# A change to a kernel

A Trainium2 kernel in raw Bass. Each change is traced through the code before it is run; then its result is given, and at the end why.

## The inputs

From the reference program:

~~~python
D_MODEL = 1024
BATCH = 1
SEQ = 128
DEPTH = 2
DEC_BATCH = 1
DEC_SEQ = 256
PAST_LEN = 128
GRID_W = 64
MIX_W = 512
HG_HEADS = 4
HG_DK = 128
HG_DV = MIX_W // HG_HEADS
HG_CHUNK = 16
ML_HEADS = 4
ML_DK = 128
ML_DV = MIX_W // ML_HEADS
ML_CHUNK = 64
MB_HEADS = 8
MB_HEADDIM = MIX_W // MB_HEADS
MB_DINNER = MIX_W
MB_GROUPS = 2
MB_DSTATE = 64
MB_CONV = 3
MB_XBC = MB_DINNER + 2 * MB_GROUPS * MB_DSTATE
MB_CHUNK = 64
D_FF = 2816
N_BRANCH = 3
N_MOD = 9
ALPHA = (2 * DEPTH) ** 0.25
BETA = (8 * DEPTH) ** -0.25
LN_EPS = 1e-5
RMS_EPS = 1e-6
IN_SIZES = (HG_HEADS * HG_DK, HG_HEADS * HG_DV, HG_HEADS * HG_DV, 2 * HG_HEADS * HG_DK,
            ML_HEADS * ML_DK, ML_HEADS * ML_DK, ML_HEADS * ML_DV, ML_HEADS * ML_DV, 2 * ML_HEADS, 2 * ML_HEADS,
            MB_DINNER, MB_XBC, 2 * MB_HEADS, N_BRANCH * D_MODEL)
D_IN = sum(IN_SIZES)
kernel_name = 'hybrid_diffusion_prefix_trunk'
~~~

The reference program's inputs, by name, type and shape:

~~~text
x_prompt: float32 [1, 128, 1024]
x_sample: float32 [1, 256, 1024]
state_hgrn: float32 [1, 2, 2, 4, 128, 128]
state_mlstm_C: float32 [1, 2, 2, 4, 128, 128]
state_mlstm_n: float32 [1, 2, 2, 4, 128]
state_mlstm_m: float32 [1, 2, 2, 4]
state_ssd: float32 [1, 2, 2, 8, 64, 64]
c: float32 [1, 1024]
c_ctx: float32 [1024]
w_mod: float32 [2, 1024, 9216]
b_mod: float32 [2, 9216]
ln_g: float32 [2, 3, 1024]
ln_b: float32 [2, 3, 1024]
ffn_w_gu: float32 [2, 2, 1024, 5632]
ffn_w_down: float32 [2, 2, 2816, 1024]
w_in: float32 [2, 1024, 8992]
hg_lb: float32 [2, 2, 512]
hg_norm_g: float32 [2, 512]
ml_gate_b: float32 [2, 2, 2, 4]
ml_norm_g: float32 [2, 512]
mb_conv_w: float32 [2, 3, 768]
mb_conv_b: float32 [2, 768]
mb_dt_bias: float32 [2, 2, 8]
mb_a_log: float32 [2, 2, 8]
mb_d: float32 [2, 8]
mb_norm_g: float32 [2, 512]
w_branch: float32 [2, 3, 512, 1024]
w_out: float32 [2, 1024, 1024]
~~~

## The kernel

This version passes the check below. Parts that the changes do not touch are left out, as marked.

~~~python
import math
from contextlib import ExitStack
import numpy as np
import concourse.bass as bass
from concourse import mybir
F32 = mybir.dt.float32
F32R = mybir.dt.float32r
U8 = mybir.dt.uint8
ALU = mybir.AluOpType
ACT = mybir.ActivationFunctionType
AX = mybir.AxisListType
P = 128
D = 1024
L = 2
NC_TOK, NL_TOK = 128, 256
T = NC_TOK + NL_TOK
# ... lines 17 to 27 left out
C1 = P + 1
# ... lines 29 to 43 left out
NM = 4
# ... lines 45 to 47 left out
def row_units():
    made, n = [], 0
    for l in range(L):
# ... lines 51 to 62 left out
        for (phase, at_, unit), u in zip(plan, ROW_BLOCKS[l]):
            made.append((n, l, phase, at_, unit, u))
            n += 1
    return made
# ... lines 67 to 70 left out
def sequence(l):
    first = parts_of("gu", 0, 4)
    gap, rest = mods(0), parts_of("gu", 4, U_GU)
    return {
# ... lines 75 to 80 left out
        "ml": [(n, b, 0) for n, b in (("xbc", 0), ("bg", 2), ("xbc", 1), ("bg", 3), ("xbc", 2), ("bg", 4),
                                      ("xbc", 3), ("bg", 5), ("xbc", 4), ("xbc", 5))],
        "nm": parts_of("mz", 0, 1),
# ... lines 84 to 89 left out
SLOTS = {"hg": (10, 8) + (19,) * 7 + (8,) * 3, "n0": (40, 40, 10, 6), "ml": (1,) * 8, "nm": (4, 1, 1), "si": (1,) * 6,
# ... lines 91 to 107 left out
PAR, _n = {}, 0
for _name, _w in (("bmod", 72), ("ln", 48), ("normg", 12), ("convw", 18), ("convb", 6), ("row", 4),
                  ("mbd", 8)):
# ... lines 111 to 117 stand in the diff
         "md_hi": 24, "md_lo": 24, "md_t": 24, "ml_cu": 8, "ml_h": 8, "ml_i2": 8, "ml_it": 8, "ml_iw": 8,
         "ml_kw": 8, "nm_ms": 3, "nm_out": 9, "nm_sd": 3, "nm_sq": 9, "nm_tr": 9, "nm_y": 9, "post": 24, "pr_bc": 24,
         "pr_e": 24, "pr_n": 24, "pr_qk": 6, "pr_s": 24, "pr_x": 24, "resid": 24, "row_a": 6, "row_d": 4, "row_p": 1,
# ... lines 121 to 124 left out
def build(nc, ins, outs):
    ctx = ExitStack()
    with ctx:
# ... lines 128 to 139 left out
        h_hi = sb("h_hi", [P, KC, T], F32R)
        h_lo = sb("h_lo", [P, KC, T], F32R)
# ... lines 142 to 164 left out
        convh = sb("convh", [P, 24])
# ... lines 166 to 169 left out
        def region(start, *parts):
            made = []
# ... lines 172 to 181 left out
        made, e9 = region(e0, *[(f"mrow{i}", [P, D]) for i in range(NM)], ("cnd", [P, 2, D]), ("mprod", [P, D]))
# ... lines 183 to 211 left out
        (kw0, kw1, tmpa, tmpb, den, cs, mkt, hout), xs0 = region(
            es, ("kw0", [P, 2, P]), ("kw1", [P, 2, P]), ("tmpa", [P, NT, C1]), ("tmpb", [P, NT, C1]),
            ("den", [P, 2, NT]), ("cs", [P, 2, NH, C1]), ("mkt", [P, NT, MIX]), ("hout", [P, NT, MIX]))
# ... lines 215 to 218 left out
        pt, pr, st, kw, co = (pt0, pt1), (pr0, pr1, pr2), (st0, st1), (kw0, kw1), (co0, co1)
        (cbuf0, cbuf1), e6 = region(mz0, ("cbuf0", [P, T]), ("cbuf1", [P, T]))
        assert e6 <= mz0 + 6144
        cbuf = (cbuf0, cbuf1)
# ... lines 223 to 228 left out
        (y_hi, y_lo, zt0, zt1), e8 = region(
            mix0 + 6144 + GB * T * 4, ("y_hi", [P, 3, NH, T], F32R), ("y_lo", [P, 3, NH, T], F32R),
            ("zt0", [P, 2, T]), ("zt1", [P, 2, T]))
# ... lines 232 to 248 left out
        banks8 = ctx.enter_context(nc.psum_tensor("ps", [P, 8, 512], F32))
        ps = [banks8[:, i, :] for i in range(8)]
# ... lines 251 to 254 left out
        w_split = sem("w_split")
# ... lines 256 to 269 left out
        per_layer, now = [], {"l": 0, "p": None}
        def signal(owner, name):
            made_ = sem(name)
            per_layer.append((made_, name))
            return made_
        def passed(signal_):
            return now["l"] * next(TOTAL.get(n, 0) for s_, n in per_layer if s_ is signal_)
# ... lines 277 to 281 left out
        act_done = signal("dve", "act_done")
# ... lines 283 to 298 left out
        post = signal("dve", "post")
# ... lines 300 to 321 left out
        pr_x = signal("dve", "pr_x")
# ... lines 323 to 333 left out
        sd_p = signal("pe", "sd_p")
        sd_o = signal("dve", "sd_o")
        sd_y = signal("dve", "sd_y")
# ... lines 337 to 342 stand in the diff
        start_v = sem("start_v")
        co_stored = [sem(f"co_stored{i}") for i in range(2)]
        STORES = 6
        ROW_W, ROW_T, ROW_TA = 3, 4, 5
        POST_CV, POST_MZ = 15, 21
# ... lines 348 to 359 left out
            def done(self):
                self.eng.wait_ge(self.sem, self.off + self.n)
        UF1, UD1, UM = 0, U_GU + 4, U_F1
        BANKS = {"gu": (0, 1, 2, 3), "gr": (0, 1), "hf": (2, 3, 0, 1), "hq": (2, 3, 0, 1), "mq": (1, 0), "mk": (1, 0), "xbc": (0, 0, 0, 0, 0, 1)}
        WIDE = {"hi": (4, 5, 6), "hg": (7, 2, 3), "mv": (1, 2, 3), "mo": (1, 2, 3), "mz": (6, 4, 0)}
        GATE_BANKS = {"n0": (0, 1), "ml": (1,), "si": (0, 1), "sp": (1, 3), "n2": (0, 1, 5)}
        TURN_BANKS = ((4, 5, 6), (2, 3, 2), (2, 3, 2))
        OUT_BANKS = (4, 5, 0, 1, 0, 1, 0, 1)
        COST = {"fm": 42, "tm": 42, "mod": 10, "turn": 5}
        def kind_of(name):
            return "tm" if name in TM else name if name in ("mod", "turn") else "fm"
        def banks_of(phase, name, b):
            if name in WIDE:
                return WIDE[name]
# ... lines 374 to 377 left out
        class Plan:
# ... lines 379 to 385 left out
            def number(self, l):
                self.made, self.order, self.parts, at_unit = {}, [], {}, 0
                for phase, seq in self.seq.items():
# ... lines 389 to 392 left out
                    for name, b, m in seq:
                        kind = kind_of(name)
                        if m == 0:
                            self.made[name, b] = (kind, (name, b), [], banks_of(phase, name, b))
                        item = self.made[name, b]
# ... lines 398 to 407 left out
                self.made["mod", 2][2][3] = self.UF2 + 7
                self.first_evac, n = {}, 0
                for item in self.order:
                    if item[1][0] != "xbc":
# ... lines 412 to 414 left out
            def items(self, *names):
                return [it for it in self.order if it[1][0] in names]
            def emptied(self, item, bank):
                what = item[1]
                if what[0] == "xbc":
# ... lines 420 to 467 left out
        def my():
            return now["p"]
# ... lines 470 to 475 left out
        def unit_done(eng, l, k):
            eng.wait_ge(w_used, glob(l, k + (1 + NSET)))
# ... lines 478 to 542 left out
        def _(pool):
            def low(s, w):
                nc.gpsimd.tensor_tensor(wlo[s][:, 0:w], raw[s][:, 0:w], whi[s][:, 0:w].bitcast(F32),
                                        ALU.subtract).then_inc(w_split, 1)
# ... lines 547 to 559 left out
        def _(pe):
# ... lines 561 to 585 left out
            def first_units(l, u0, made):
                for c in range(KC):
                    pe.wait_ge(md_lo, made + c + 1 + passed(md_lo))
# ... lines 589 to 634 left out
            def ffn(l, j, u0):
# ... lines 636 to 657 left out
                def down(i, k):
                    b, third = (k - first) // KTHIRDS, (k - first) % KTHIRDS
                    unit_split(pe, l, i(1) + k)
                    pe.wait_ge(act_done, NF * j + min(NF, KC * (third + 1)) + passed(act_done))
# ... lines 662 to 815 left out
            def spread(r, rr, bank, read):
                if read > 0:
                    pe.wait_ge(pr_x, read + passed(pr_x))
                row = picked[:, rr // 32, rr % 32:rr % 32 + 1].to_broadcast([P, P])
                mm(ps[bank][:, 0:T], row, x5_hi[:, :], start=True, stop=False)
                mm(ps[bank][:, 0:T], row, x5_lo[:, :], start=False, stop=True).then_inc(pr_bc, 1)
            def mlstm(l):
# ... lines 823 to 827 left out
                def decay(r):
                    spread(r, 32 * (r % 2) + r // 2, 2, r)
                def second(r):
# ... lines 831 to 833 left out
                    mm(ps[6 + r % 2][:, C1:2 * C1], mq[:, h, t2 * P:(t2 + 1) * P], cs[:, d, h, :], start=True,
# ... lines 835 to 839 left out
                for r in range(8):
# ... lines 841 to 851 left out
                    for t in range(NT):
                        last = mm(ps[4 + r % 2][:, t * C1:(t + 1) * C1], st[r % 2][:, t * P:(t + 1) * P],
                                  va[:, t, h, :], start=True, stop=True)
                    last.then_inc(pr_n, 1)
# ... lines 856 to 861 stand in the diff
                    mm(it[:, C1:2 * C1], kw[r % 2][:, 0, :], va[:, 0, h, :], start=True, stop=True)
                    mm(it[:, 2 * C1:3 * C1], kw[r % 2][:, 1, :], va[:, t1, h, :], start=True, stop=True)
                    mm(it[:, 0:C1], mq[:, h, t1 * P:(t1 + 1) * P], cs[:, d, h, :], start=True,
                           stop=True).then_inc(ml_it, 1)
                second(7)
            def ssd(l):
                pe.wait_ge(post, POST_CV + 6 + passed(post))
                clear("nm", 6)
# ... lines 870 to 907 left out
                def group(g):
                    if g:
                        pe.wait_ge(pr_s, 8 + 8 * g + passed(pr_s))
                    gp = slice(64 * g, 64 * g + 64)
                    for t in range(NT):
                        c = slice(t * P, (t + 1) * P)
                        last = mm(ps[2][:, c], xs[gp, 4, c], xs[gp, 5, c], start=True, stop=True)
                    last.then_inc(pr_qk, 1)
                def decay(r):
                    spread(8 + r, 64 + 32 * (r % 2) + r // 2, 0, 8 + r)
                clear("si", 0)
                decay(0)
                inter(1, 1, 6)
                pe.wait_ge(sd_o, 7 + passed(sd_o))
                group(0)
                decay(1)
# ... lines 924 to 939 left out
            def branches(l):
                n = 0
                for mblk in range(4):
                    for c in range(3):
                        if mblk == 0:
                            pe.wait_ge(br_y, c + 1 + passed(br_y))
                        u = UM + my().U_IN + 3 * mblk + c
# ... lines 947 to 950 left out
                        if n >= 2:
                            pe.wait_ge(br_z, n - 1 + passed(br_z))
# ... lines 953 to 962 left out
            def out_proj(l):
                u0 = UM + my().U_IN + U_BR
                for c in range(KC):
                    pe.wait_ge(br_hi, c + 1 + passed(br_hi))
# ... lines 967 to 1019 left out
        def _(act):
            af = nc.scalar.activation
            step = Steps(act, act_step)
            def round_unit(turn_, s, w=UW):
                act.wait_ge(raw_loaded[s], (turn_ + 1) * 16)
                act.copy(whi[s][:, 0:w], raw[s][:, 0:w]).then_inc(w_hi, 1)
# ... lines 1026 to 1037 left out
            af(cond_t[:, :, :], cond[:, :, :], ACT.Tanh, scale=0.5).then_inc(ready, 1)
            act.wait_ge(ready, 4)
            af(lb_w[:, 0:2, :], lb_w[:, 0:2, :], ACT.Exp).then_inc(ready, 1)
            for m in range(AHEAD):
                round_unit(0, m)
            def first_row(g):
# ... lines 1044 to 1046 left out
                act.copy(modrows[g % 2][0:4, :], ps[g % 2][0:4, :]).then_inc(rows0_out, 1)
# ... lines 1048 to 1053 left out
            def modulated(j, n, scale, bias):
                if n >= 2:
                    act.wait_ge(md_lo, KC * j + n - 1 + passed(md_lo))
                for gi, (a, b) in enumerate(GROUPS):
                    last = af(ht[n % 2][:, a:b], x[:, n, a:b], ACT.Identity, bias=bias[:, n, gi:gi + 1],
                              scale=scale[:, n, gi:gi + 1])
                last.then_inc(md_t, 1)
                act.wait_ge(md_t, KC * j + n + 1 + passed(md_t))
                act.copy(h_hi[:, n, :], ht[n % 2][:, :]).then_inc(md_hi, 1)
            def squared(j, n):
# ... lines 1064 to 1066 left out
                af(sq[n % 2][:, :], x[:, n, :], ACT.Square).then_inc(ln_sq, 1)
            def layer_norm(l, j):
# ... lines 1069 to 1075 left out
                af(std[:, 6:9], std[:, 6:9], ACT.Sqrt, scale=ALPHA ** 2, bias=eps[:, 0:1]).then_inc(ln_std, 1)
# ... lines 1077 to 1085 left out
                for n in range(KC):
                    last = af(x[:, n, :], x[:, n, :], ACT.Identity, bias=pars[now["l"]][:, lnp + 8 + n:lnp + 9 + n],
                              scale=pars[now["l"]][:, lnp + n:lnp + n + 1])
# ... lines 1089 to 1092 left out
            def conditioned(n, first, turn_):
# ... lines 1094 to 1096 left out
                for i in range(2):
                    af(banks8[:, 4 + 2 * i:6 + 2 * i, :].rearrange("p a b -> p (a b)"), cnd[:, i, :], ACT.Tanh,
                       scale=0.5).then_inc(cnd_t, 1)
            def ffn(l, j, u0):
                def gate_up(i, k, m, gate):
# ... lines 1102 to 1104 left out
                    if m % 2:
                        unit_done(act, l, i(1) + gate)
                        act.wait_ge(gated, i(2) + (m // 2 + NF * j + 1) + passed(gated))
                        af(tb[jj][:, :], ps[2 * jj][:, 0:T], ACT.Tanh, scale=0.5).then_inc(gate_t, 1)
                if j == 0:
                    for item, part, ends in my().parts["f1"]:
                        what, b = item[1]
                        if what == "gu":
                            gate_up(lambda n: 0, item[2][0], b, my().made["gu", b // 2 * 2][2][0])
# ... lines 1114 to 1141 left out
            def project_out(l, item, body):
# ... lines 1143 to 1145 left out
                else:
                    unit_done(act, l, units[-1])
                    if kind == "mod" and what[1] + passed(turned):
                        act.wait_ge(turned, what[1] + passed(turned))
# ... lines 1150 to 1155 stand in the diff
                if slot and held:
                    late_out(l, phase, slot - 1)
                for item, part, ends in my().FILL[phase, slot]:
# ... lines 1159 to 1167 left out
            def tmp_free(buf_user):
                if buf_user > 0:
                    act.wait_ge(post, buf_user + passed(post))
            def normed(l, b, src, groups, width, phase):
                lnp = PAR["normg"] + 4 * b
                dst = (y_hg, y_ml, y_mb)[b]
                def turned_out(t):
                    act.wait_ge(nm_tr, b * NT + t + 1 + passed(nm_tr))
                    for g in range(NH):
                        last = af(dst[:, g, t * P:(t + 1) * P], ps[TURN_BANKS[b][t]][:, g * P:(g + 1) * P], ACT.Copy,
                                  scale=pars[now["l"]][:, lnp + g:lnp + g + 1])
                    last.then_inc(nm_out, 1)
                flat = dst[:, :, :].rearrange("p a b -> p (a b)")
                lead = [it[2][part] for slot in range(2) for it, part, _ in my().FILL[phase, slot] if it[0] != "turn"][:3 if b == 0 else 4]
# ... lines 1182 to 1186 left out
                for t in range(NT):
# ... lines 1188 to 1193 left out
                    af(flat[:, t * MIX:(t + 1) * MIX], src(t), ACT.Square).then_inc(nm_sq, 1)
# ... lines 1195 to 1199 left out
                af(nsm[:, 1, 0:n], nsm[:, 0, 0:n], ACT.Sqrt, scale=1.0 / width, bias=eps[:, 1:2]).then_inc(nm_sd, 1)
                if b == 0:
                    fill_out(l, phase, 0, lead)
                if b == 1:
                    af(eps[:, 2 + l:3 + l], eps[:, 1:2], ACT.Tanh)
# ... lines 1205 to 1213 left out
            def branch_in(b, yb):
                act.wait_ge(nm_out, (b + 1) * NT + passed(nm_out))
                act.copy(y_hi[:, b, :, :], yb[:, :, :]).then_inc(br_a, 1)
            def keys_out(t):
                act.wait_ge(tr_pe, 4 + t + 1 + passed(tr_pe))
                act.copy(mkt[:, t, :], ps[(7, 3)[t % 2]][:, :]).then_inc(tr_act, 1)
# ... lines 1220 to 1246 left out
            def hgrn(l):
                for slot in range(len(SLOTS["hg"])):
# ... lines 1249 to 1251 left out
                    if 0 <= j < len(LEVELS):
# ... lines 1253 to 1255 left out
                        else:
                            act.wait_ge(post, 8 + passed(post))
                            act.wait_ge(hg_m, NT + passed(hg_m))
                        act.copy(y_hg[:, :, :].rearrange("p g t -> p (g t)").rearrange(
# ... lines 1260 to 1265 left out
            def rows_begun():
                act.wait_ge(row_d, 1 + passed(row_d))
                af(r_e[:, :], r_w[:, :], ACT.Abs).then_inc(row_a, 1)
                act.wait_ge(row_a, 1 + passed(row_a))
                af(r_e[:, :], r_e[:, :], ACT.Exp, scale=-1.0).then_inc(row_a, 1)
                af(coef[:, :], pars[now["l"]][:, PAR["row"] + 1:PAR["row"] + 2], ACT.Exp).then_inc(row_a, 1)
            def rows_log():
                act.wait_ge(row_d, 2 + passed(row_d))
                af(r_u[:, :], r_u[:, :], ACT.Ln).then_inc(row_a, 1)
            def rows_weights():
                act.wait_ge(row_d, ROW_W + passed(row_d))
                for t in range(NT):
                    last = af(x_2[0:64, t * P:(t + 1) * P], r_N[0:64, t * P:(t + 1) * P], ACT.Exp, scale=-1.0,
                              bias=minit[0:64, t:t + 1])
                af(x_3[:, :], x_3[:, :], ACT.Exp)
                af(x_4[:, :], x_4[:, :], ACT.Exp).then_inc(row_a, 1)
            def rows_turned(l):
                for i, ti in enumerate((t_1, t_2, t_3, t_4)):
                    act.wait_ge(tr_pe, i + 1 + passed(tr_pe))
                    act.copy(ti[:, :, :].rearrange("p a b -> p (a b)"), ps[i % 2][:, 0:T]).then_inc(tr_act, 1)
                act.wait_ge(row_p, 1 + passed(row_p))
                act.mul(wb[:, :], ps[0][:, 0:P], float(D)).then_inc(row_a, 1)
                for d in range(2):
                    act.dma_start(outs["m"][l, d], mout[32 * d:32 * d + NH, :]).then_inc(stored, 16)
            def pair(r, rr):
                act.wait_ge(pr_x, r + 1 + passed(pr_x))
# ... lines 1292 to 1295 left out
                for t in range(NT):
                    c = slice(t * P, (t + 1) * P)
                    last = af(pr[r % 3][:, c], pt[r % 2][:, c], ACT.Exp, bias=t_1[:, t, rr:rr + 1])
                last.then_inc(pr_e, 1)
            def mlstm(l):
                def weigh(r):
                    d, h = r % 2, r // 2
                    it, rr = ps[6 + r % 2], 32 * d + h
                    act.wait_ge(ml_i2, r + 1 + passed(ml_i2))
                    if r:
                        act.wait_ge(ml_h, r + passed(ml_h))
# ... lines 1307 to 1312 stand in the diff
                for r in range(8):
                    if r < 6:
                        pair(r + 2, 32 * (r % 2) + (r + 2) // 2)
# ... lines 1316 to 1320 left out
            def ssd(l):
                for t in range(NT):
                    act.wait_ge(tr_pe, 7 + 2 * t + 1 + passed(tr_pe))
                    act.copy(xt[:, t, :], ps[(5, 3)[t % 2]][:, :]).then_inc(tr_act, 1)
                    act.wait_ge(tr_pe, 7 + 2 * t + 2 + passed(tr_pe))
                    act.copy(bt[:, t, :], ps[(6, 7)[t % 2]][:, 0:P]).then_inc(tr_act, 1)
# ... lines 1327 to 1342 left out
            def branches(l):
                ahead(l, UM + my().U_IN - 1)
                branch_in(2, y_mb)
# ... lines 1346 to 1351 stand in the diff
                    if k:
                        squared(1, k - 1)
            for l in range(L):
# ... lines 1355 to 1365 left out
                for item, part, ends in my().parts["hd"]:
# ... lines 1367 to 1377 left out
                    if what == "gr":
                        body = lambda n, bank: act.copy((ga, gb)[b][:, :], bank[:, 0:T])
                    elif what == "hf":
                        d, h = b // NH, b % NH
                        def body(n, bank):
                            return af(kk[:, d, h, :], bank[:, 0:T], ACT.Tanh, scale=0.5)
                    elif what == "hq":
                        def body(n, bank):
                            nonlocal nsil
                            tmp_free(8 + nsil - 1 if nsil >= 2 else 0)
                            af(q[:, b, :], bank[:, 0:T], ACT.Copy, scale=0.5)
                            ins_ = af(sil[nsil % 2][:, 0:T], bank[:, 0:T], ACT.Tanh, scale=0.5)
                            nsil += 1
                            return ins_
                    elif what == "hi":
                        def body(n, bank):
                            return act.copy(v[:, n, :], bank[:, :])
                    else:
                        def body(n, bank):
                            nonlocal nsil
                            tmp_free(8 + nsil - 1)
                            af(hgate[:, n, :], bank[:, :], ACT.Copy, scale=0.5)
# ... lines 1400 to 1418 left out
                for p_ in range(2):
                    act.wait_ge(co_stored[p_], (l + 1) * 64)
# ... lines 1421 to 1427 left out
        def _(dve):
            tt, ts, stt = nc.vector.tensor_tensor, nc.vector.tensor_scalar, nc.vector.scalar_tensor_tensor
            cp = nc.vector.tensor_copy
# ... lines 1431 to 1435 left out
            stt(cond_t[:, :, :], cond_t[:, :, :], 1.0, cond[:, :, :], ALU.add, ALU.mult).then_inc(ready, 1)
            dve.wait_ge(ready, 2)
            ts(cond[:, :, :], cond_t[:, :, :], 0.5, None, ALU.mult).then_inc(ready, 1)
            dve.wait_ge(ready, 3)
            cp(cond_s[:, :, 0:2], cond[:, :, :]).then_inc(start_v, 1)
            dve.wait_ge(start_v, 1)
            tt(cond_s[:, :, 2:4], cond[:, :, :], cond_s[:, :, 0:2].bitcast(F32), ALU.subtract).then_inc(start_v, 1)
            tt(lb_w[:, 2, :], lb_in[:, 0, :], lb_in[:, 1, :], ALU.max).then_inc(start_v, 1)
            dve.wait_ge(start_v, 3)
            tt(lb_w[:, 0:2, :], lb_in[:, :, :], lb_w[:, 2:3, :].to_broadcast([P, 2, 8]),
               ALU.subtract).then_inc(ready, 1)
            def mod_unit(i, m):
                s = m % NSET
                dve.wait_ge(w_hi, i(1) + (m + 1))
                tt(wlo[s][:, LOW0:UW], raw[s][:, LOW0:UW], whi[s][:, LOW0:UW].bitcast(F32),
                   ALU.subtract).then_inc(low0, 1)
# ... lines 1452 to 1486 left out
            def low(j, n):
                dve.wait_ge(md_hi, KC * j + n + 1 + passed(md_hi))
                tt(h_lo[:, n, :], ht[n % 2][:, :], h_hi[:, n, :].bitcast(F32), ALU.subtract).then_inc(md_lo, 1)
            def layer_norm(l, j):
                mean, rs = ps[4][:, 0:T], ps[5][:, 0:T]
                dve.wait_ge(ln_acc, 2 * j + 1 + passed(ln_acc))
                cp(std[:, 0:3], ps[2][:, 0:3]).then_inc(ln_mean, 1)
# ... lines 1494 to 1497 left out
                tt(std[:, 6:9], ps[3][:, 0:3], std[:, 3:6], ALU.subtract).then_inc(ln_var, 1)
# ... lines 1499 to 1525 left out
            def conditioned(n):
                for i in range(2):
                    dve.wait_ge(cnd_t, 2 * n + i + 1)
                    bank = banks8[:, 4 + 2 * i:6 + 2 * i, :].rearrange("p a b -> p (a b)")
                    stt(bank, bank, 1.0, cnd[:, i, :], ALU.add, ALU.mult).then_inc(cnd_y, 1)
# ... lines 1531 to 1547 left out
            def ffn(l, j, u0):
                n0 = step.n
                def pair_done(i, f, jj, up):
                    dve.wait_ge(gate_t, f + (NF * j + 1) + passed(gate_t))
                    if j or f >= 2:
                        dve.wait_ge(act_done, f + (NF * j - 1) + passed(act_done))
# ... lines 1554 to 1562 left out
                    tt(act_lo[:, at_f, :], vb[jj][:, :].unsqueeze(1),
                       act_hi[:, at_f, :].bitcast(F32), ALU.subtract).then_inc(act_done, 1)
# ... lines 1565 to 1598 left out
            def f2_mods(l):
                dve.wait_ge(evac, my().first_evac["turn", 2] + 1 + passed(evac))
                dve.wait_ge(row_used, rows_until(l, "f2"))
                for first, last in ((6, 7), (7, ITEMS[l] // 2)):
                    if last > first:
                        a, z_, b0 = KC * first, KC * last, PAR["bmod"]
                        adaln(MOD_ORDER[first:last], modr[:, a:z_, :], pars[now["l"]][:, b0 + a:b0 + z_], finished)
            def down(l, j):
                lnp = PAR["ln"] + 16 * j
                if j < 2 or l < L - 1:
                    first = (3 * j + 3) % 9
                    sh, sc = (mod[:, (first + i) * KC:(first + 1 + i) * KC, :] for i in range(2))
                    g, b = (pars[now["l"]][:, lnp + KC * i:lnp + KC * (i + 1)].unsqueeze(2).to_broadcast([P, KC, 2])
# ... lines 1612 to 1631 left out
                for n in range(KC):
                    unit_done(dve, l, first + (1 if j == 1 else KTHIRDS) * n)
                    bank = ps[OUT_BANKS[n] if j == 1 else n % 2]
                    for gi, (a, b_) in enumerate(GROUPS):
                        last = stt(x[:, n, a:b_], bank[:, a:b_], mod[:, col + n, gi:gi + 1], x[:, n, a:b_], ALU.mult,
# ... lines 1637 to 1639 left out
                        row_blocks(l, "down", n)
                    if n < KC - 1:
                        summed(n)
# ... lines 1643 to 1653 stand in the diff
                step.done()
                for first, end in GROUPS:
                    last = stt(c[:, first:end - 1], bank[:, first + 1:end], tap(2), c[:, first:end - 1], ALU.mult,
                               ALU.add)
                last.then_inc(sd_w, 1)
            def conv_done(b):
                dve.wait_ge(sd_w, b + 1 + passed(sd_w))
                dve.wait_ge(cv_t, b + 1 + passed(cv_t))
                stt(xs[:, b, :], ps[my().made["xbc", b][3][0]][:, 0:T], 1.0, cbuf[b % 2][:, :], ALU.add,
                    ALU.mult).then_inc(post, 1)
            def normed(l, b, src, gate_, groups):
# ... lines 1665 to 1676 left out
                for t in range(NT):
# ... lines 1678 to 1683 left out
                    if groups == 1:
                        last = ts(out[:, :, :].rearrange("p a b -> p (a b)"), y, nsm[:, 2, t:t + 1], None, ALU.mult)
                    else:
                        for g in range(NH):
                            k = slice(g * P, (g + 1) * P)
                            last = stt(out[:, g, :], y[:, k], nsm[:, 2, t * NH + g:t * NH + g + 1], gate_[:, t, k],
                                       ALU.mult, ALU.mult)
                    last.then_inc(nm_y, 1)
            def branch_low(b, yb):
                dve.wait_ge(br_a, b + 1 + passed(br_a))
                tt(y_lo[:, b, :, :], yb[:, :, :], y_hi[:, b, :, :].bitcast(F32), ALU.subtract).then_inc(br_y, 1)
            def hgrn_in():
                for item in my().items("hf", "hq"):
                    what, b = item[1]
                    dve.wait_ge(evac, my().first_evac[item[1]] + 1 + passed(evac))
                    if what == "hf":
                        d, h = b // NH, b % NH
                        ts(fd[:, d, h, :], kk[:, d, h, :], om[:, b:b + 1], lbp[:, b:b + 1], ALU.mult, ALU.add)
                        ts(kk[:, d, h, :], kk[:, d, h, :], nom[:, b:b + 1], om[:, b:b + 1], ALU.mult,
                           ALU.add).then_inc(post, 1)
                        continue
                    if b == 0:
                        dve.wait_ge(post, 8 + passed(post))
                        step(tt(y_hg[:, :, :], kk[:, 0, :, :], kk[:, 1, :, :], ALU.add))
                    stt(q[:, b, :], sil[b % 2][:, 0:T], 1.0, q[:, b, :], ALU.add, ALU.mult).then_inc(post, 1)
                    dve.wait_ge(post, 8 + b + 1 + passed(post))
# ... lines 1710 to 1714 left out
            def hgrn_gate():
                for n in range(NT):
                    dve.wait_ge(evac, my().first_evac["hg", 0] + n + 1 + passed(evac))
                    stt(hgate[:, n, :], sil[(NH + n) % 2], 1.0, hgate[:, n, :], ALU.add, ALU.mult).then_inc(post, 1)
            def hgrn():
                halves = lambda a, h: a.rearrange("p (b two h) -> p b two h", two=2, h=h)
                dve.wait_ge(post, 8 + NH + NT + passed(post))
# ... lines 1722 to 1747 left out
                def turned_keys(i):
# ... lines 1749 to 1751 left out
                    cp(kT[i % 2][:, :, :], ps[2 + i % 2].rearrange("p (a b) -> p a b", b=P)).then_inc(hg_k, 1)
                def state(i):
                    d, t = HG_STATES[i]
                    dve.wait_ge(hg_p, i + 1 + passed(hg_p))
                    if t == 0:
                        cp(so[d], ps[7].rearrange("p (a b) -> p a b", b=P)).then_inc(hg_s, 1)
# ... lines 1758 to 1772 left out
            def rows():
# ... lines 1774 to 1783 left out
                ts(r_w[:, :], ga[:, :], col(0), sgn[:, :], ALU.add, ALU.mult).then_inc(row_d, 1)
# ... lines 1785 to 1787 left out
                stt(r_n[:, :], r_u[:, :], -1.0, r_e[:, :], ALU.add, ALU.subtract).then_inc(row_d, 1)
# ... lines 1789 to 1810 left out
                s_(cp(minit[fw, 1:2], pars[now["l"]][fw, pr_ + 3:pr_ + 4]))
                s_(cp(minit[bw, 0:1], cr[bw, 0, P:C1]))
                s_(tt(minit[bw, 2:3], pars[now["l"]][bw, pr_ + 3:pr_ + 4], cr[bw, 2, P:C1], ALU.add))
# ... lines 1814 to 1824 left out
                s_(tt(minit[fw, 2:3], r_N[fw, 2 * P - 1:2 * P], cr[fw, 1, P:C1], ALU.add))
                s_(tt(minit[bw, 1:2], r_N[bw, 2 * P:2 * P + 1], cr[bw, 1, P:C1], ALU.add))
                running(2, False)
                running(1, True)
                step(tt(mout[fw, :], r_N[fw, P - 1:P], cr[fw, 0, P:C1], ALU.add))
                step(cp(mout[bw, :], r_N[bw, 0:1]))
                step(ts(x_5[0:64, :], r_N[0:64, :], -1.0, None, ALU.mult))
                step(stt(v3(x_3)[fw], inc_[fw], -1.0, v3(r_N)[fw], ALU.mult, ALU.subtract))
                step(tt(v3(x_3)[bw], exc[bw], v3(r_N)[bw], ALU.subtract))
                step(cp(v3(x_3)[f64], inc_[f64]))
                tot = cr[:, :, P:C1].to_broadcast([P, NT, P])
                step(tt(v3(x_3)[b96], tot[b96], exc[b96], ALU.subtract))
                step(nc.vector.memset(x_4[0:64, :], 0.0))
                step(tt(v3(x_4)[f64], tot[f64], inc_[f64], ALU.subtract))
                step.done()
                s_(cp(x5_hi[:, :], x_5[:, :]))
                step(tt(x5_lo[:, :], x_5[:, :], x5_hi[:, :].bitcast(F32), ALU.subtract))
                cp(v3(x_4)[b96], exc[b96]).then_inc(row_d, 1)
            def rows_last():
# ... lines 1844 to 1846 left out
                step(cp(lastw[fw, :], x_2[fw, 2 * P - 1:2 * P]))
                step(cp(lastw[bw, :], x_2[bw, 2 * P:2 * P + 1]))
                step(cp(lastw[f64, :], x_3[f64, 2 * P - 1:2 * P]))
                step(cp(lastw[b96, :], x_3[b96, 2 * P:2 * P + 1]))
                step.done()
                ts(dlast[:, :], ident[:, :], lastw[:, :], None, ALU.mult).then_inc(row_d, 1)
                dve.wait_ge(row_d, 4 + passed(row_d))
            def exps(r, d):
                dve.wait_ge(pr_bc, r + 1 + passed(pr_bc))
                if r >= 2:
                    dve.wait_ge(pr_e, r - 1 + passed(pr_e))
                tt(pt[r % 2][:, :].rearrange("p (a b) -> p a b", b=P),
                   neg[:, d:d + 1, :].to_broadcast([P, NT, P]),
                   ps[2 if r < 8 else 0][:, 0:T].rearrange("p (a b) -> p a b", b=P), ALU.add).then_inc(pr_x, 1)
            def scores(r, bank, nqk, rr=None):
                dve.wait_ge(pr_e, r + 1 + passed(pr_e))
                dve.wait_ge(pr_qk, nqk + passed(pr_qk))
                if r >= 2:
                    dve.wait_ge(pr_n, r - 1 + passed(pr_n))
                if rr is None:
                    tt(st[r % 2][:, :], pr[r % 3][:, :], bank[:, 0:T], ALU.mult).then_inc(pr_s, 1)
                    return
                for t in range(NT):
                    c = slice(t * P, (t + 1) * P)
                    last = stt(st[r % 2][:, c], pr[r % 3][:, c], t_2[:, t, rr:rr + 1], bank[:, c], ALU.mult, ALU.mult)
                last.then_inc(pr_s, 1)
            def mlstm(l):
                def weights(r):
# ... lines 1875 to 1877 left out
                    for n, t in enumerate((0, 1 + d)):
                        lastc = t * P + (P - 1 if d == 0 else 0)
                        last = ts(kw[r % 2][:, n, :], mkt[:, t, h * P:(h + 1) * P],
                                  pr[r % 3][:, lastc:lastc + 1], None, ALU.mult)
                    last.then_inc(ml_kw, 1)
# ... lines 1883 to 1892 stand in the diff
                def heads(r):
                    h, d = r // 2, r % 2
                    rr = 32 * d + h
                    dve.wait_ge(pr_n, r + 1 + passed(pr_n))
                    dve.wait_ge(ml_iw, r + 1 + passed(ml_iw))
                    nm = ps[4 + r % 2][:, 0:3 * C1].rearrange("p (a b) -> p a b", b=C1)
                    step(cp(tmpb[:, 0, :], nm[:, 0, :]))
                    step(tt(tmpb[:, 1:3, :], tmpa[:, 1:3, :], nm[:, 1:3, :], ALU.add))
                    step.done()
                    dn = tmpb[:, :, P:C1].rearrange("p a b -> p (a b)")
                    step(stt(den[:, 0, :], dn, -1.0, dn, ALU.mult, ALU.max))
                    step.done()
                    step(tt(den[:, 0, :], den[:, 0, :], t_3[:, :, rr], ALU.max))
# ... lines 1906 to 1908 left out
                    for t in range(NT):
                        dst = hout[:, t, h * P:(h + 1) * P]
                        if d == 0:
                            last = ts(dst, tmpb[:, t, 0:P], den[:, 1, t:t + 1], None, ALU.mult)
                        else:
                            last = stt(dst, tmpb[:, t, 0:P], den[:, 1, t:t + 1], dst, ALU.mult, ALU.add)
                    last.then_inc(ml_h, 1)
                exps(0, 0)
                exps(1, 1)
                for r in range(8):
                    if r < 6:
                        exps(r + 2, r % 2)
                    scores(r, ps[3], r // 2 + 1)
                    weights(r)
                    if r < 7:
                        for b in my().XBC["ml", r]:
                            taps(l, b)
                        for b in my().XBC["ml", r]:
                            conv_done(b)
# ... lines 1928 to 1937 left out
            def ssd():
# ... lines 1939 to 1946 left out
                def prompt_state(d):
                    dve.wait_ge(sd_p, 1 + 3 * d + passed(sd_p))
                    for g in range(2):
                        last = cp((ho0, ho1)[d][64 * g:64 * g + 64, :, :], states(ps[3], g))
# ... lines 1951 to 1989 left out
                md = pars[now["l"]][:, PAR["mbd"]:PAR["mbd"] + 8].unsqueeze(2).to_broadcast([P, SH, SP_])
                def skipped(t):
                    dst = xw[(2, 0, 1)[t]]
                    step(tt(v8(dst[:, :]), v8(xt[:, t, :]), md, ALU.mult))
                    if t:
                        step.done()
                        step(tt(yx[:, t - 1, :], yx[:, t - 1, :], dst[:, :], ALU.add))
                exps(9, 1)
                for r in range(16):
                    if r < 14:
                        exps(10 + r, r % 2)
                    scores(8 + r, ps[2], 5 + r // 8, 64 + 32 * (r % 2) + r // 2)
                    if r in (2, 5, 8):
                        skipped(r // 3)
                dve.wait_ge(pr_n, 24 + passed(pr_n))
                step.done()
                for t in range(NT):
                    y = ps[4 + t][:, :]
                    step(tt(y, y, yx[:, t - 1, :] if t else xw[2][:, :], ALU.add))
                    step.done()
                    stt(mz[:, t, :], mz[:, t, :], 0.5, y, ALU.mult, ALU.mult).then_inc(sd_y, 1)
            def branches(l):
                branch_low(2, y_mb)
                n = 0
                for mblk in range(4):
                    if mblk == 1:
# ... lines 2016 to 2018 left out
                        adaln(MOD_ORDER[3:6], modr[:, a:z_, :], pars[now["l"]][:, b0 + a:b0 + z_], finished)
                    z = (zt0, zt1)[mblk % 2]
                    for c in range(3):
                        unit_done(dve, l, UM + my().U_IN + n)
                        for j in range(2):
                            bank = ps[2 * (n % 2) + j][:, 0:T]
                            gt = gate(8 * c + 2 * mblk + j)[:, 0, :]
                            if c == 0:
                                if mblk >= 2:
                                    dve.wait_ge(br_hi, 2 * (mblk - 1) + passed(br_hi))
                                last = stt(z[:, j, :], gt, 1.0, bank, ALU.add, ALU.mult)
                            else:
                                last = stt(gt, gt, 1.0, bank, ALU.add, ALU.mult)
                        last.then_inc(br_z, 1)
# ... lines 2033 to 2049 stand in the diff
                    for _ in range(2):
                        dve.sem_inc(gated, 1)
                        dve.sem_inc(resid, 1)
# ... lines 2053 to 2063 left out
                step(nc.vector.memset(va[:, :, :, P:C1].rearrange("p a b c -> p (a b c)"), 1.0))
                step(ts(mo[:, :, :], mo[:, :, :], 0.5, 0.5, ALU.mult, ALU.add))
# ... lines 2066 to 2068 left out
                for n in range(NT):
                    dve.wait_ge(evac, my().first_evac["mz", 0] + n + 1 + passed(evac))
                    stt(mz[:, n, :], mz[:, n, :], 1.0, ps[WIDE["mz"][n]][:, :], ALU.add, ALU.mult).then_inc(post, 1)
# ... lines 2072 to 2078 left out
def constants():
# ... lines 2080 to 2084 left out
    for n, h in enumerate(LEVELS):
# ... lines 2086 to 2211 left out
~~~

## The check

Each version is built for the chip and then run in the instruction-level simulator with its race detector on. The run must end, and the outputs must be finite and agree with the reference within bounds. A version can fail by a data race, a semaphore race, a deadlock, NaN or inf, wrong values, a read of memory that it has not written, or a refusal by the build. The simulator fills memory that was never written with NaN and refuses most reads of bytes that still belong to an earlier tile.

## Change 1, to the kernel above

~~~diff
--- before.py
+++ after.py
@@ -111,7 +111,7 @@
     PAR[_name] = _n
     _n += _w
 NPAR = _n
-TOTAL = {"br_a": 3, "br_hi": 8, "br_y": 3, "br_z": 12, "cv_t": 6, "act_done": 44,
+TOTAL = {"br_a": 3, "br_c": 4, "br_s": 4, "co_made": 8, "cv_m": 6, "br_hi": 8, "br_y": 3, "br_z": 12, "cv_t": 6, "act_done": 44,
          "gate_t": 44, "gated": 44, "hg_a": 7, "hg_c": 10, "hg_i": 1, "hg_k": 4, "hg_m": 10, "hg_p": 4, "hg_s": 4, "hg_t": 4,
          "hg_u": 9, "hg_x": 7, "ln_acc": 6, "ln_bc": 6, "ln_mean": 3, "ln_out": 24, "ln_rs": 3, "ln_s": 21, "ln_sq": 24, "ln_std": 3,
          "ln_var": 3, "ln_x": 3,
@@ -337,6 +337,10 @@
         cv_t = signal("act", "cv_t")
         br_z = signal("dve", "br_z")
         br_hi = signal("dve", "br_hi")
+        br_s = signal("dve", "br_s")
+        br_c = signal("act", "br_c")
+        co_made = signal("act", "co_made")
+        cv_m = signal("act", "cv_m")
         turned = signal("pe", "turned")
         br_a = signal("act", "br_a")
         br_y = signal("dve", "br_y")
@@ -856,6 +860,8 @@
                     if d == 1 and h < 3:
                         head(h + 1)
                     pe.wait_ge(ml_kw, r + 1 + passed(ml_kw))
+                    if r >= 2:
+                        pe.wait_ge(co_made, r - 1 + passed(co_made))
                     if r == 1:
                         clear("n0", 7)
                     it, t1 = ps[6 + r % 2], 1 + d
@@ -1150,6 +1156,11 @@
                 for n in range(len(banks)):
                     body(n, ps[banks[n]]).then_inc(evac, 1)
             def conv_out(b, bank):
+                unit_done(act, now["l"], my().made["xbc", b][2][0])
+                if b >= 2:
+                    act.wait_ge(post, POST_CV + b - 1 + passed(post))
+                af(cbuf[b % 2][:, :], bank[:, 0:T], ACT.Identity, scale=convh[:, 3 * b + 1:3 * b + 2],
+                   bias=convh[:, 18 + b:19 + b]).then_inc(cv_m, 1)
                 act.wait_ge(sd_w, b + 1 + passed(sd_w))
                 af(bank[:, 0:T], cbuf[b % 2][:, :], ACT.Tanh).then_inc(cv_t, 1)
             def fill_out(l, phase, slot, led=(), held=True):
@@ -1307,6 +1318,10 @@
                     af(tmpa[:, 1 + d, :], it[:, 0:C1], ACT.Copy, scale=t_2[:, 1 + d, rr:rr + 1])
                     af(tmpa[:, 2 - d, :], it[:, C1:2 * C1], ACT.Copy,
                        scale=t_2[:, 2 - d, rr:rr + 1]).then_inc(ml_iw, 1)
+                    if r >= 2:
+                        act.wait_ge(co_stored[r % 2], l * 64 + 16 * (r // 2))
+                    act.copy(co[r % 2][:, :], it[:, C1:2 * C1]).then_inc(co_made, 1)
+                    act.wait_ge(co_made, r + 1 + passed(co_made))
                     act.dma_start(outs["mlstm"][l, d, h], co[r % 2][:, :]).then_inc(co_stored[r % 2], 16)
                 pair(0, 0)
                 pair(1, 32)
@@ -1346,6 +1361,12 @@
                 for mblk in range(4):
                     for c in range(3):
                         ahead(l, UM + my().U_IN + 3 * mblk + c)
+                        if mblk and c == 1:
+                            summed_high(mblk - 1)
+                summed_high(3)
+            def summed_high(mblk):
+                act.wait_ge(br_s, mblk + 1 + passed(br_s))
+                act.mul(h_hi[:, 2 * mblk:2 * mblk + 2, :], (zt0, zt1)[mblk % 2][:, :, :], 0.5).then_inc(br_c, 1)
             def out_proj(l):
                 for k in range(U_OUT):
                     ahead(l, UM + my().U_IN + U_BR + k)
@@ -1643,11 +1664,8 @@
             def taps(l, b):
                 bank, c = ps[my().made["xbc", b][3][0]], cbuf[b % 2]
                 tap = lambda j: convh[:, 3 * b + j:3 * b + j + 1]
-                if b >= 2:
-                    dve.wait_ge(post, POST_CV + b - 1 + passed(post))
                 unit_done(dve, l, my().made["xbc", b][2][0])
-                step(ts(c[:, :], bank[:, 0:T], tap(1), convh[:, 18 + b:19 + b], ALU.mult, ALU.add))
-                step.done()
+                dve.wait_ge(cv_m, b + 1 + passed(cv_m))
                 for first, end in GROUPS:
                     step(stt(c[:, first + 1:end], bank[:, first:end - 1], tap(0), c[:, first + 1:end], ALU.mult,
                              ALU.add))
@@ -1883,10 +1901,7 @@
                 def carry(r):
                     h, d = r // 2, r % 2
                     dve.wait_ge(ml_it, r + 1 + passed(ml_it))
-                    if r >= 2:
-                        dve.wait_ge(co_stored[r % 2], l * 64 + 16 * (r // 2))
                     it = ps[6 + r % 2]
-                    cp(co[r % 2][:, :], it[:, C1:2 * C1])
                     rr = 32 * d + h
                     stt(cs[:, d, h, :], cs[:, d, h, :], wb[:, rr:rr + 1], it[:, 2 * C1:3 * C1], ALU.mult,
                         ALU.add).then_inc(ml_cu, 1)
@@ -2033,17 +2048,23 @@
                         if c:
                             dve.wait_ge(br_z, n + 1 + passed(br_z))
                             g2 = gate(8 * c + 2 * mblk, 2)
-                            step(tt(z[:, :, :], z[:, :, :], g2, ALU.add))
-                            step.done()
+                            added = tt(z[:, :, :], z[:, :, :], g2, ALU.add)
+                            if c == 2:
+                                added.then_inc(br_s, 1)
+                            else:
+                                step(added)
+                                step.done()
                         n += 1
-                    step.done()
-                    ks = (2 * mblk, 2 * mblk + 1)
-                    for j, k in enumerate(ks):
-                        step(ts(h_hi[:, k, :], z[:, j, :], 0.5, None, ALU.mult))
-                    step.done()
-                    for j, k in enumerate(ks):
-                        stt(h_lo[:, k, :], z[:, j, :], 0.5, h_hi[:, k, :].bitcast(F32), ALU.mult,
-                            ALU.subtract).then_inc(br_hi, 1)
+                        if mblk and c == 1:
+                            summed_low(mblk - 1)
+                summed_low(3)
+            def summed_low(mblk):
+                z = (zt0, zt1)[mblk % 2]
+                dve.wait_ge(br_c, mblk + 1 + passed(br_c))
+                for j in range(2):
+                    k = 2 * mblk + j
+                    stt(h_lo[:, k, :], z[:, j, :], 0.5, h_hi[:, k, :].bitcast(F32), ALU.mult,
+                        ALU.subtract).then_inc(br_hi, 1)
             for l in range(L):
                 enter(l)
                 if l == 0:
~~~

### Trace

1. The diff, hunk by hunk.
 - `TOTAL` gains `br_c` 4, `br_s` 4, `co_made` 8 and `cv_m` 6.
 - Four signals are created: `br_s` (DVE), and `br_c`, `co_made`, `cv_m` (ACT).
 - PE `mlstm`: for r >= 2 a wait `co_made >= r - 1` before the writes to `ps[6 + r % 2]`.
 - ACT `conv_out`: the middle tap now writes `cbuf[b % 2]` from the bank, with `convh` as scale and bias, and signals `cv_m`.
 - ACT `weigh`: a `co_stored` wait, a copy of `it[:, C1:2*C1]` into `co[r % 2]`, `co_made`, then the DMA.
 - ACT `branches`: `summed_high` writes two chunks of `h_hi` from `zt`.
 - DVE `taps`: the first step and its post wait are removed, and a `cv_m` wait is added.
 - DVE `carry`: the `co` copy and `co_stored` wait are removed.
 - DVE `branches`: `br_s` goes on the c == 2 add, and `summed_low` is deferred to the next mblk.

2. Totals. `conv_out` runs for b = 0..5, so `cv_m` is 6. `weigh` runs for r = 0..7, so `co_made` is 8. `summed_high` runs for mblk 0, 1, 2 and 3, so `br_c` is 4. The c == 2 add runs four times, so `br_s` is 4. `br_hi` stays at 2 x 4 = 8. All agree with `TOTAL`, so `passed` gives correct offsets in layer 1.

3. Convolution: can DVE and ACT wait on each other? DVE `taps(b)` waits `cv_m >= b+1`. ACT reaches that increment after `unit_done` and, for b >= 2, `post >= POST_CV + b - 1`. For b = 2 that is 16, given by `conv_done(0)`; for b = 5 it is 19, given by `conv_done(3)`. The old DVE wait in `taps` demanded the same count, so two blocks in one `XBC` group behave as before. ACT had to reach `conv_out(b)` before `conv_done(b)` already, because of `cv_t`, and within the loop over r only other `taps` calls stand between. No new cycle appears.

4. Convolution data. ACT reads the PSUM bank and writes SBUF, both legal for ScalarE. Bank sharing is serial: the ACT read ends at `cv_m`, DVE side taps follow, `sd_w` releases the ACT Tanh into the bank, and `cv_t` releases `conv_done`. The overwrite of `cbuf[b % 2]` follows the b-2 reader through `post`. The formula scale * x + bias equals the old mult and add, with the same columns `3*b+1` and `18+b`. The writer of `convh` is in left-out lines; ACT has waited for `pr_x` from DVE's mlstm phase by then, which orders it behind earlier DVE work. This part holds.

5. Branches, mblk 0 to 1. At mblk 0, c == 2, the add signals `br_s` = 1. At mblk 1, c == 1, ACT waits `br_s >= 1`, writes `h_hi[:, 0:2, :]` from `zt0` and gives `br_c` = 1; DVE waits `br_c >= 1`, writes `h_lo` 0 and 1, and `br_hi` becomes 2. Is `zt0` reused too early? At mblk 2, c == 0, DVE waits `br_hi >= 2*(2-1)` = 2, already given in mblk 1, and `br_c` covers ACT's read. At mblk 3 it waits for 4, given at mblk 2. The last pair goes through the trailing calls. The c == 1 add still has `step.done()` before the c == 2 add reads z. ACT's block on `br_s` asks only for units before the current mblk, whose weights it has already rounded. It closes.

6. The PE wait in mlstm. At r = 2 PE wants `co_made >= 1`, given by `weigh(0)`; at r = 7 it wants 6, given by `weigh(5)`. `weigh(r-2)` needs `ml_i2 >= r-1` and `ml_h >= r-2`, both from earlier rounds. The bytes `it[:, 0:C1]` that PE overwrites were already read by that same `weigh`, so PE depended on it before. The exact position of the `second` call within the loop is left out; nothing printed makes a cycle.

7. The `co` buffer. ACT waits `co_stored[r % 2] >= l*64 + 16*(r//2)` before rewriting: r = 2 waits for 16 in layer 0, r = 7 for 48. The DMA follows a wait on `co_made >= r+1`. The Trainium skill's DMA page says the full 16 marks landed data, and each slot has its own semaphore with one DMA in flight. Buffer ordering is sound.

8. What does the moved copy read? For each r, PE writes `mm(it[:, C1:2 * C1], kw[r % 2][:, 0, :], va[:, 0, h, :])`. That is the prompt's final state, weighted keys times values of tile 0, and it is what `outs["mlstm"]` should receive. The old `carry` copied it right after `ml_it >= r+1`, before its own `ml_cu`.

9. Who else writes those bytes? `second(r)` issues `mm(ps[6 + r % 2][:, C1:2 * C1], mq[:, h, t2 * P:(t2 + 1) * P], cs[:, d, h, :], start=True,`. It uses the same bank and columns C1 to 2*C1 = 129 to 257. `start=True` overwrites there, as the skill's PSUM page describes for `first_mm`. The product is queries times the carried state, not the state to be stored.

10. Which contents does ACT see? `weigh(r)` begins with `act.wait_ge(ml_i2, r + 1 + passed(ml_i2))`, then reads `it[:, C1:2 * C1]` scaled by `t_2[:, 2 - d, ...]` into `tmpa[:, 2 - d, :]`. That is the query contribution for the second tile, so the bytes must hold `second(r)`'s product at this point. The new `act.copy(co[r % 2][:, :], it[:, C1:2 * C1])` stands after those reads and nothing restores the earlier product. At r = 0 `co[0]` takes `mq` of the second latent tile times `cs`; r = 1..7 likewise, in both layers.

11. Could this show as a race instead? The PE overwrite precedes `ml_i2`, and the copy follows that wait, so the accesses are ordered. PE's next write to the bank waits for `co_made`. After r = 7 the next user of bank 7 is guarded in left-out lines; a guard on `ml_iw` or `ml_h` alone could leave a window, but that is only possible. The data is finite and written.

12. Weighing. The conv and branch moves hold, and no deadlock is visible. The `mlstm` state output receives query-times-state products on every schedule, finite but unrelated to the reference state. The forecast is wrong values in the `mlstm` output, with a small remainder for a race on bank 7 after r = 7.

Verdict before the run: it gives wrong values (chance of passing: 3 in 100).

### Result

The version failed with a data race.

~~~text
PsumBankConflict: PSUM bank conflict (core 0): PE WRITE(ps) and the earlier Activation READ(ps) both use PSUM bank 6, partitions 0-31, and nothing orders them: the earlier instruction is Activation instruction #409 and engine PE is only synchronized with Activation instructions through #408.
Prior Instruction I-14969 : ACT TensorCopy wait:S[co_stored0]>=48 out=[dt.float32@co0_174_set:[[129, 128], [1, 129]]] in=[dt.float32@ps_set+3201:[[4096, 128], [1, 129]]]  update:S[co_made]++1
Current Instruction I-5782 :  PE Matmult wait:S[w_split]>=143 out=[dt.float32@ps_set+3072:[[4096, 128], [1, 512]]] in=[dt.float32r@whi4_59_set:[[1024, 128], [1, 512]], dt.float32r@h_hi_68_set:[[3072, 128], [1, 128]]] start_tensor_calc=True stop_tensor_calc=False tile_size=(128, 128) tile_position=(0, 0) 
~~~

## Trying a fix

The prior access is the moved `act.copy` at r = 6 of layer 0: `co0`, `co_stored0 >= 48`, input 3201 = 6 * 512 + 129. Its successor is a 512-column matmul at 3072, likely the `mz` block on bank 6. PE is synchronized through #408, evidently the `tmpa` read that gives `ml_iw`; the copy is #409, behind it. So the window that step 11 left possible is real, already at r = 6. Steps 9 and 10 also hold: the copy reads `second(r)`'s product. Placing it before `ml_iw` cures only the race. The repair must also preserve the prompt product. Columns `2 * C1:3 * C1` are spent once `carry` signals `ml_cu`, which `second` likely awaits because it reads the updated `cs`. Moving `second`'s output and its ACT read there preserves `C1:2 * C1` without making DVE wait for ACT inside `carry`, which might close a cycle through left-out call orders.

~~~diff
--- before.py
+++ after.py
@@ -836,5 +836,5 @@
                     pe.wait_ge(ml_cu, r + 1 + passed(ml_cu))
                     t2 = 2 - d
-                    mm(ps[6 + r % 2][:, C1:2 * C1], mq[:, h, t2 * P:(t2 + 1) * P], cs[:, d, h, :], start=True,
+                    mm(ps[6 + r % 2][:, 2 * C1:3 * C1], mq[:, h, t2 * P:(t2 + 1) * P], cs[:, d, h, :], start=True,
                        stop=True).then_inc(ml_i2, 1)
                 decay(0)
@@ -1316,10 +1316,10 @@
                     if r:
                         act.wait_ge(ml_h, r + passed(ml_h))
-                    af(tmpa[:, 1 + d, :], it[:, 0:C1], ACT.Copy, scale=t_2[:, 1 + d, rr:rr + 1])
-                    af(tmpa[:, 2 - d, :], it[:, C1:2 * C1], ACT.Copy,
-                       scale=t_2[:, 2 - d, rr:rr + 1]).then_inc(ml_iw, 1)
                     if r >= 2:
                         act.wait_ge(co_stored[r % 2], l * 64 + 16 * (r // 2))
                     act.copy(co[r % 2][:, :], it[:, C1:2 * C1]).then_inc(co_made, 1)
+                    af(tmpa[:, 1 + d, :], it[:, 0:C1], ACT.Copy, scale=t_2[:, 1 + d, rr:rr + 1])
+                    af(tmpa[:, 2 - d, :], it[:, 2 * C1:3 * C1], ACT.Copy,
+                       scale=t_2[:, 2 - d, rr:rr + 1]).then_inc(ml_iw, 1)
                     act.wait_ge(co_made, r + 1 + passed(co_made))
                     act.dma_start(outs["mlstm"][l, d, h], co[r % 2][:, :]).then_inc(co_stored[r % 2], 16)
~~~

The copy is now ahead of the read that signals `ml_iw`, so the guard that reached #408 covers it in bank 6. `C1:2 * C1` keeps the prompt product until PE's write two rounds later, which waits for `co_made`. All three products still end at column 387 of 512, and no count changes. The remaining risk is a left-out wait in `second` that does not follow `ml_cu`, or a fault in the branch move, which the run had not reached. Passing is likely. Chance of passing: 82 in 100.

The patched version passed the check.

The pass confirms that the race is gone and that the outputs agree with the reference; the patched version was not run on a chip. It cures the fault. No run tested the column move alone. It rests on the wait of `second` for `ml_cu`, which is not a left-out guess: the patch's first context line prints `pe.wait_ge(ml_cu, r + 1 + passed(ml_cu))` ahead of the product. The reorder rests on the guard that brings PE behind `ml_iw`; its lines are left out, and only the message's #408 and the pass speak for it. The copy stays on ACT, but the `tmpa` reads and `ml_iw` now come after it and its `co_stored` wait. No other printed place needs mending.

## Why change 1 failed

Two accesses to one PSUM bank and quadrant from different engines need an ordering that covers the earlier of them. The message states that rule. The Trainium skill's PSUM page agrees that a TensorE write and a ScalarE read of one bank and quadrant at once raise `PSUM_COLLISION` and corrupt the read, so a chip is exposed too. Before the change the `ml_iw` activation was ACT's last read of the bank in a round.

The trace in hindsight. Step 11 went wrong: "PE's next write to the bank waits for `co_made`". That holds only where the loop writes the bank again. Step 6 had already counted "at r = 7 it wants 6, given by `weigh(5)`", which leaves `weigh(6)` on bank 6 and `weigh(7)` on bank 7 uncovered. Step 11 named only bank 7 and left the guard to unseen lines, although `WIDE["mz"]` = (6, 4, 0) is in print and shows a later PE user of bank 6.

Step 12 also ranked wrong values above a race, although the race detector stopped the run in layer 0, before any output was compared.

The wrong-value fault of steps 8 to 10 follows from the printed lines, but no run showed it alone. The patched version does not have it, because `second` now writes, and `weigh` now reads, its product at `2 * C1:3 * C1`.

To carry over. When a read of a PSUM bank moves to another engine and behind that engine's old last signal, compare the total of the new semaphore with the largest value the next writer waits for, and follow the last trips on each bank to the bank's next user outside the loop. That user need not wait for the new semaphore itself: a later signal of the reading engine, on a compute instruction, that it is already brought behind covers the read too, as `ml_iw` does in the patch.
